# A change to a kernel

A Trainium2 kernel in Tile for eight cores. Each change is traced through the code before it is run; then its result is given, and at the end why.

## The inputs

From the reference program:

~~~python
D_MODEL = 1024
BATCH = 1
SEQ = 1024
DEPTH = 1
MEM_LEN = 256
C_CONV = D_MODEL
CONV_WIDTH = 31
SB_HEADS = 16
SB_HEAD_DIM = D_MODEL // SB_HEADS
D_ATT = SB_HEADS * SB_HEAD_DIM
N_BRANCHES = 2
D_IN = 2 * C_CONV + 3 * D_ATT + N_BRANCHES * D_MODEL
Q_BLOCK = 128
XA_HEADS = 4
XA_HEAD_DIM = D_MODEL // XA_HEADS
PEER_HEADS = 8
PEER_KEYS = 128
PEER_EXPERTS = PEER_KEYS * PEER_KEYS
PEER_QDIM = 256
PEER_HALF = PEER_QDIM // 2
PEER_TOPK = 16
TOK_BLOCK = 128
EPS = 1e-6
kernel_name = "hybrid_conv_stickbreak_peer_block"
_drawn_inputs = setup_float32
def setup_float32(seed: int = 0) -> dict:
    key = jax.random.key(0)
    ks = jax.random.split(key, 26)
    def nrm(k, shape, scale):
        return jax.random.normal(k, shape, jnp.float32) * scale
    def gain(k, shape):
        return 1.0 + 0.01 * jax.random.normal(k, shape, jnp.float32)
    L = DEPTH
    return {
        "x": nrm(ks[0], (BATCH, SEQ, D_MODEL), 1.0),
        "mem": nrm(ks[1], (BATCH, MEM_LEN, D_MODEL), 1.0),
        "norm_mix_g": gain(ks[2], (L, D_MODEL)),
        "w_in": nrm(ks[3], (L, D_MODEL, D_IN), D_MODEL ** -0.5),
        "b_gate": nrm(ks[4], (L, N_BRANCHES * D_MODEL), 0.1),
        "conv_dw_w": nrm(ks[5], (L, CONV_WIDTH, C_CONV), CONV_WIDTH ** -0.5),
        "conv_dw_b": nrm(ks[6], (L, C_CONV), 0.02),
        "conv_ln_g": gain(ks[7], (L, C_CONV)),
        "conv_ln_b": nrm(ks[8], (L, C_CONV), 0.02),
        "w_conv_out": nrm(ks[9], (L, C_CONV, D_MODEL), C_CONV ** -0.5),
        "w_attn_out": nrm(ks[10], (L, D_ATT, D_MODEL), D_ATT ** -0.5),
        "w_out": nrm(ks[11], (L, D_MODEL, D_MODEL), D_MODEL ** -0.5),
        "norm_xattn_g": gain(ks[12], (L, D_MODEL)),
        "norm_mem_g": gain(ks[13], (L, D_MODEL)),
        "w_xq": nrm(ks[14], (L, D_MODEL, D_MODEL), D_MODEL ** -0.5),
        "w_xkv": nrm(ks[15], (L, D_MODEL, 2 * D_MODEL), D_MODEL ** -0.5),
        "w_xo": nrm(ks[16], (L, D_MODEL, D_MODEL), D_MODEL ** -0.5),
        "norm_ffn_g": gain(ks[17], (L, D_MODEL)),
        "w_peer_q": nrm(ks[18], (L, D_MODEL, PEER_HEADS * PEER_QDIM), D_MODEL ** -0.5),
        "peer_sub_keys": nrm(ks[19], (L, 2, PEER_KEYS, PEER_HALF), PEER_HALF ** -0.5),
        "peer_u": nrm(ks[20], (L, PEER_EXPERTS, D_MODEL), D_MODEL ** -0.5),
        "peer_v": nrm(ks[21], (L, PEER_EXPERTS, D_MODEL), PEER_HEADS ** -0.5),
        "norm_final_g": gain(ks[22], (D_MODEL,)),
    }
def setup_float32(seed=0):
    import zlib
    import numpy as np
    out = dict(_drawn_inputs(seed))
    spreads = {}
    factors = {'norm_mix_g': 4.025,
     'conv_ln_g': 5.307,
     'conv_ln_b': 3.843,
     'norm_xattn_g': 8.0,
     'norm_mem_g': 8.0,
     'norm_ffn_g': 26.352,
     'norm_final_g': 31.792}
    for name, (base, spread) in spreads.items():
        noise = np.random.default_rng([zlib.crc32(name.encode()), seed]).standard_normal(out[name].shape)
        drawn = base * np.exp(spread * noise) if base else spread * noise
        out[name] = __import__('jax').numpy.asarray(drawn.astype(out[name].dtype))
    for name, factor in factors.items():
        out[name] = (out[name] * factor).astype(out[name].dtype)
    return out
def setup_inputs():
    return {k: jnp.asarray(v).astype(jnp.bfloat16) for k, v in setup_float32(0).items()}
~~~

## The kernel

This version passes the check below. Parts that the changes do not touch are left out, as marked.

~~~python
import random
import concourse.bass as bass
from concourse import mybir
from concourse.masks import make_identity
DT = mybir.dt
F32, BF, HF = DT.float32, DT.bfloat16, DT.float16
AL = mybir.AluOpType
AF = mybir.ActivationFunctionType
AX = mybir.AxisListType
RG = [list(range(8))]
CORES = ("core_a", "core_b", "hbm")
EPS = 1e-6
_DBG = None
def input_shard_spec():
    return {
        "conv_dw_w": (None, None, CORES),
        "conv_dw_b": (None, CORES),
        "peer_u": (None, CORES, None),
        "peer_v": (None, CORES, None),
    }
NPE, NPO = 13, 6
LIFE = {
    "xn": (16384, 0, 0), "xh": (16384, 0, 4), "xl": (16384, 0, 2),
    "wq": (2048, 0, 1), "wk": (2048, 0, 1), "wv": (2048, 0, 2),
    "wa": (2048, 0, 1), "wg": (2048, 0, 1), "wc": (2048, 0, 4), "wt": (2048, 0, 4),
    "rbc": (4096, 0, 4), "diag": (NPE * 256, 0, 3),
    "memn": (4096, 2, 6), "wxk": (2048, 2, 6), "wxv": (2048, 2, 6),
    "m0": (4096, 5, 5), "m1": (4096, 5, 5), "mh": (4096, 5, 6), "ml": (4096, 5, 6), "kv32": (2048, 5, 6), "rmb": (1024, 5, 6),
    "kvs": (2048, 5, 9), "kvall": (16384, 6, 9),
    "t0": (4096, 1, 2), "t1": (4096, 1, 2), "t2": (4096, 1, 2),
    "qh": (2048, 1, 4), "ql": (2048, 1, 4), "kh": (2048, 1, 4), "kl": (2048, 1, 4),
    "vh": (2048, 1, 4), "vl": (2048, 1, 4),
    "b0": (4096, 2, 4), "b1": (4096, 2, 4), "c0": (4128, 2, 4), "c1": (4128, 2, 4),
    "w0": (2048, 2, 4), "w1": (2048, 2, 4), "w2": (2048, 2, 4), "w3": (2048, 2, 4),
    "T0": (2048, 2, 4), "T1": (2048, 2, 4),
    "snd2": (12288, 2, 5), "u": (2112, 1, 3), "u32": (4224, 1, 3), "ya": (4096, 1, 3), "yb": (4096, 1, 3), "yc0": (4096, 1, 3), "yc1": (4096, 1, 3),
    "snd1": (4096, 2, 4), "rcv1": (4096, 4, 5), "rcv2": (12288, 5, 8),
    "Wc": (16384, 1, 5), "Wa": (16384, 3, 5), "Wo": (16384, 3, 8),
    "Wxq": (16384, 6, 9), "Wxo": (16384, 7, 10),
    "xo": (2048, 0, 1), "xT": (2048, 1, 8),
    "un4": (2048, 4, 9), "un5": (2048, 4, 9), "un0": (2048, 4, 9), "un1": (2048, 4, 9), "un2": (2048, 4, 9), "un3": (2048, 4, 9),
    "uT": (32768, 5, 13),
    "k0": (4096, 4, 11), "k1": (4096, 4, 11), "k2": (4096, 4, 11), "k3": (4096, 5, 11),
    "ah": (2048, 4, 11), "al": (2048, 4, 11), "bh": (2048, 5, 11), "bl": (2048, 5, 11),
    "x1": (4096, 8, 10), "p": (2048, 9, 10), "pT": (2048, 9, 10),
    "x2": (4096, 10, 18), "h3": (2048, 10, 11), "h3all": (16384, 10, 13),
    "wpo": (4096, 4, 5), "wpT": (4096, 5, 6), "Wps": (4096, 5, 9), "Wpa": (32768, 9, 17),
    "sc": (8192, 11, 12),
    "ge0": (16384, 12, 15), "ge1": (16384, 12, 17),
    "Gs0": (16384, 13, 14), "Gs1": (16384, 13, 14), "Gr0": (16384, 13, 15), "Gr1": (16384, 14, 15),
    "s00": (8192, 15, 16), "r00": (8192, 15, 16), "s10": (4096, 16, 17), "r10": (4096, 16, 17),
    "s20": (2048, 17, 18), "r20": (2048, 17, 18), "s21": (2048, 17, 18), "r21": (2048, 17, 18),
    "cand": (8192, 12, 12), "eq1": (4096, 12, 12), "eq2": (4096, 12, 12),
    "sel": (768, 12, 13), "selT": (1536, 13, 13),
    "oA0": (4096, 13, 13), "oA1": (4096, 13, 13), "oB0": (4096, 13, 13), "oB1": (4096, 13, 13),
    "x30": (2048, 16, 17), "xg0": (2048, 16, 17), "sq0": (1024, 16, 17), "xb0": (1024, 16, 17), "os0": (2048, 16, 17),
    "x31": (1024, 17, 18), "xg1": (1024, 17, 18), "sq1": (512, 17, 18), "xb1": (512, 17, 18), "os1": (2048, 17, 18),
    "x32": (1024, 18, 18), "xg2": (1024, 18, 18), "sq2": (512, 18, 18), "os2": (2048, 18, 18),
    "oa0": (16384, 16, 18), "oa1": (16384, 17, 18), "oa2": (16384, 18, 18),
}
def _pack(order, limit):
    pos = {}
    for n in order:
        sz, s, e = LIFE[n]
        sz = (sz + 31) // 32 * 32
        busy = sorted((pos[m], pos[m] + (LIFE[m][0] + 31) // 32 * 32) for m in pos
                      if not (LIFE[m][2] < s or LIFE[m][1] > e))
        o = 0
        for a, b in busy:
            if o + sz <= a:
# ... lines 71 to 76 left out
def _place(limit):
    rnd = random.Random(1)
    for i in range(4000):
        mag = 0.0 if i == 0 else 0.6
        order = sorted(LIFE, key=lambda n: (-LIFE[n][0] * (1 + (LIFE[n][2] - LIFE[n][1]) / 64) * (1 + mag * rnd.random()),
                                            LIFE[n][1], n))
        pos = _pack(order, limit)
        if pos:
            return pos
    raise AssertionError("SBUF plan does not fit")
def kernel(tc, ins, outs):
    nc = tc.nc
    V, S, G, PE, SY = nc.vector, nc.scalar, nc.gpsimd, nc.tensor, nc.sync
    pid = nc.partition_id()
    pos = _place(192 * 1024)
    def dump(name, ap):
        if _DBG is not None:
            _DBG(tc, name, ap)
    with tc.sbuf_pool(name="cst", bufs=1) as cp, tc.sbuf_pool(name="main", bufs=1) as mp:
        open_, pool = [], {}
        def phase(n):
            while open_:
                open_.pop().__exit__(None, None, None)
            for nm, bufs in ((("sm", 8),) if n == 2 else (("big", 3), ("sm", 2))):
                open_.append(tc.psum_pool(name="%s%d" % (nm, n), bufs=bufs))
                pool[nm] = open_[-1].__enter__()
        phase(1)
        def T(n, shape, dt):
            return mp.tile(shape, dt, name=n + "_t", tag=n, offset=pos[n])
        def big(dt=F32, w=1024):
            return pool["big"].tile([128, w], dt, name="big", tag="big")
        def sm(dt=F32, w=512):
            return pool["sm"].tile([128, w], dt, name="sm", tag="sm")
        def colls(*xs):
            with tc.collective(replica_groups=RG, shared_outs=[x[0] for x in xs], sems=len(xs)) as cc:
                incs = [cc.remote_dma_broadcast_einops(o, i, remote_sem=cc.sems[n], **{kind: pat})
                        for n, (o, i, kind, pat) in enumerate(xs)]
                for n, x in enumerate(xs):
                    cc.wait_inc(cc.sems[n], incs[n], acquire=[x[0]])
        def coll(*x):
            colls(x)
        A2A = "R p S f -> S p R f"
        AG = "R p f -> S p R f"
        def later(a, b):
            tc.add_manual_dep(a.ins, b.ins.name, mybir.DependencyInfo(mybir.DependencyClass.NoSync, mybir.DependencyReason.DATA),
                              reason="activation table order")
        def rsqrt(out, in_, scale=1.0, after=None):
            if after is not None:
                pre = S.preload_act_table_set("natural_log_exp_and_others")
                later(pre, after)
            ln = S.activation(out, in_, AF.Ln, scale=scale, bias=epsT[0:in_.shape[0], :])
            if after is not None:
                later(ln, pre)
            S.activation(out, out, AF.Exp, scale=-0.5)
        def bc(ap, n):
            return ap.unsqueeze(1).to_broadcast([128, n, ap.shape[-1]])
        def bl_(ap, n):
            return ap.unsqueeze(2).to_broadcast([128, ap.shape[1], n])
        xn = T("xn", [128, 8, 1024], BF)
        vn0 = cp.tile([8, 128], BF, name="vn0")
        S.dma_start(out=vn0[:], in_=ins["norm_mix_g"][0].rearrange("(a b) -> a b", b=128))
        xv = ins["x"][0].rearrange("(t p) d -> p t d", p=128)
        for c in range(2):
            for t in range(0, 8, 4):
                SY.dma_start(out=xn[:, t:t + 4, c * 512:c * 512 + 512], in_=xv[:, t:t + 4, c * 512:c * 512 + 512])
        vn = cp.tile([90, 128], BF, name="vn")
        def vrows(r, ap):
            S.dma_start(out=vn[r:r + ap.shape[0], :], in_=ap)
        win = ins["w_in"][0].rearrange("(k p) n -> p k n", p=128)
        def wslice(n, off):
            w = T(n, [128, 8, 128], BF)
            SY.dma_start(out=w[:], in_=win[:, :, bass.ds(pid * 128 + off, 128)])
            return w
        wg = wslice("wg", 1024)
        wa = wslice("wa", 0)
        wq = wslice("wq", 2048)
        wk = wslice("wk", 3072)
        wv = wslice("wv", 4096)
        vrows(0, ins["conv_dw_w"][0])
        vrows(31, ins["conv_dw_b"][:, :])
        vrows(32, ins["b_gate"][:, bass.ds(pid * 128, 128)])
        vrows(33, ins["b_gate"][:, bass.ds(pid * 128 + 1024, 128)])
        vrows(34, ins["norm_mem_g"][0].rearrange("(a b) -> a b", b=128))
        vrows(42, ins["norm_xattn_g"][0].rearrange("(a b) -> a b", b=128))
        vrows(50, ins["norm_ffn_g"][0].rearrange("(a b) -> a b", b=128))
        vrows(58, ins["conv_ln_g"][0].rearrange("(a b) -> a b", b=128))
        vrows(66, ins["conv_ln_b"][0].rearrange("(a b) -> a b", b=128))
        vrows(74, ins["norm_final_g"][:].rearrange("(a b) -> a b", b=128))
        vrows(82, ins["norm_mix_g"][0].rearrange("(a b) -> a b", b=128))
        DWW, DWB, BG0, BG1, GMEM, GXA, GFFN, LNG, LNB, GFIN = 0, 31, 32, 33, 34, 42, 50, 58, 66, 74
        xo = T("xo", [128, 1024], BF)
        SY.dma_start(out=xo[:], in_=ins["x"][0, bass.ds(pid * 128, 128), :])
        wc = wslice("wc", 5120)
        wt = wslice("wt", 6144)
        skn = cp.tile([128, 2, 128], BF, name="skn")
        SY.dma_start(out=skn[:], in_=ins["peer_sub_keys"][0].rearrange("a n c -> n a c"))
        def wfull(n, src):
            w = T(n, [128, 8, 1024], BF)
            SY.dma_start(out=w[:], in_=src.rearrange("(k p) n -> p k n", p=128))
            return w
        idf = cp.tile([128, 128], F32, name="idf")
        make_identity(nc, idf[:])
        idb = cp.tile([128, 128], BF, name="idb")
        V.tensor_copy(idb[:], idf[:])
        idh = cp.tile([128, 128], HF, name="idh")
        V.tensor_copy(idh[:], idf[:])
        onb = cp.tile([128, 128], BF, name="onb")
        V.memset(onb[:], 1.0 / 1024)
        zero = cp.tile([128, 1], F32, name="zero")
        V.memset(zero[:], 0.0)
        epsT = cp.tile([128, 1], F32, name="epsT")
        V.memset(epsT[:], EPS)
        msk = cp.tile([128, 128], BF, name="msk")
        V.memset(msk[:], 0.0)
        G.affine_select(out=msk[:], in_=msk[:], pattern=[[-1, 128]], compare_op=AL.is_gt, fill=-1e30, base=0, channel_multiplier=1)
        ioi = cp.tile([128, 128], DT.int32, name="ioi")
        G.iota(ioi[:], [[1, 128]], base=0, channel_multiplier=0)
        ioh = cp.tile([128, 128], HF, name="ioh")
        V.tensor_copy(ioh[:], ioi[:])
        pv = sm(BF, 1024)
        PE.transpose(pv[:, 0:8], vn0[:, :], idb[0:8, 0:8])
        gmx = cp.tile([128, 8], F32, name="gmx")
        V.tensor_copy(gmx[:], pv[:, 0:8])
        xh = T("xh", [128, 8, 1024], HF)
        xl = T("xl", [128, 8, 1024], HF)
        for k in range(8):
            ps = sm(BF, 1024) if k % 2 else big(BF, 2048)
            for t in range(8):
                PE.transpose(ps[:, t * 128:(t + 1) * 128], xn[:, t, k * 128:(k + 1) * 128], idb[:])
            S.activation(xh[:, k, :], ps[:, 0:1024], AF.Copy, scale=gmx[:, k:k + 1])
            V.scalar_tensor_tensor(xl[:, k, :], ps[:, 0:1024], gmx[:, k:k + 1], xh[:, k, :], AL.mult, AL.subtract)
        ssq = cp.tile([128, 8], F32, name="ssq")
        junk = cp.tile([128, 1024], BF, name="junk")
        for t in range(8):
            sqi = S.activation(junk[:], xn[:, t, :], AF.Square, accum_out=ssq[:, t:t + 1])
        rst = cp.tile([128, 8], F32, name="rst")
        rsqrt(rst[:], ssq[:], 1.0 / 1024, after=sqi)
        def gemm1(w, lo=True):
            ps = big()
            for hf in range(2):
                sl = slice(hf * 512, hf * 512 + 512)
                for k in range(8):
                    PE.matmul(ps[:, sl], w[:, k, :], xh[:, k, sl], start=(k == 0), stop=(k == 7 and not lo))
                    if lo:
                        PE.matmul(ps[:, sl], w[:, k, :], xl[:, k, sl], start=False, stop=(k == 7))
            return ps
        tix = [0]
        def tmp():
            n = "t%d" % (tix[0] % 3)
            tix[0] += 1
            return T(n, [128, 1024], F32)
        psg = gemm1(wg, False)
        psa = gemm1(wa, False)
        def gemm2(w, out):
            ps = big()
            out.append(ps)
            for hf in range(2):
                sl = slice(hf * 512, hf * 512 + 512)
                for k in range(8):
                    PE.matmul(ps[:, sl], w[:, k, :], xh[:, k, sl], start=(k == 0), stop=False)
                    PE.matmul(ps[:, sl], w[:, k, :], xl[:, k, sl], start=False, stop=(k == 7))
                yield
        def hilo(ps, nh, nl, eng):
            q32 = tmp()
            V.tensor_tensor(q32[:], ps[:], rbc[:], AL.mult)
            h = T(nh, [128, 1024], BF)
            S.activation(h[:], q32[:], AF.Copy)
            l = T(nl, [128, 1024], BF)
            eng.tensor_tensor(l[:], q32[:], h[:], AL.subtract)
            return h, l
        def go(g, n=99):
            for _ in range(n):
                if next(g, 0) == 0:
                    return
        def mem_a():
            mh = T("mh", [128, 8, 256], HF)
            ml = T("ml", [128, 8, 256], HF)
            for kk in range(2):
                ps = sm(BF, 1024)
                for k4 in range(4):
                    for a in range(2):
                        k = kk * 4 + k4
                        PE.transpose(ps[:, k4 * 256 + a * 128:k4 * 256 + a * 128 + 128], memn[:, a, k * 128:(k + 1) * 128], idb[:])
                kc = slice(kk * 4, kk * 4 + 4)
                m32 = T("m%d" % kk, [128, 4, 256], F32)
                V.tensor_tensor(m32[:], ps[:].rearrange("p (a b) -> p a b", b=256), bl_(vT[:, GMEM + kk * 4:GMEM + kk * 4 + 4], 256), AL.mult)
                S.activation(mh[:, kc, :], m32[:], AF.Copy)
                G.tensor_tensor(ml[:, kc, :], m32[:], mh[:, kc, :], AL.subtract)
            sm2 = cp.tile([128, 2], F32, name="sm2")
            for a in range(2):
                sqi = S.activation(junk[:], memn[:, a, :], AF.Square, accum_out=sm2[:, a:a + 1])
            rsm = cp.tile([128, 2], F32, name="rsm")
            rsqrt(rsm[:], sm2[:], 1.0 / 1024)
            return mh, ml, rsm
        def mem_b(mh, ml, rsm):
            prm = sm()
            for a in range(2):
                PE.matmul(prm[:, a * 128:(a + 1) * 128], rsm[:, a:a + 1].to_broadcast([128, 128]), idf[:], start=True, stop=True)
            rmb = T("rmb", [128, 256], F32)
            V.tensor_copy(rmb[:], prm[:, 0:256])
            kv32 = T("kv32", [128, 2, 256], F32)
            pk = sm()
            for k in range(8):
                PE.matmul(pk[:, 0:256], wxk[:, k, :], mh[:, k, :], start=(k == 0), stop=False)
                PE.matmul(pk[:, 0:256], wxk[:, k, :], ml[:, k, :], start=False, stop=(k == 7))
            V.tensor_tensor(kv32[:, 0, :], pk[:, 0:256], rmb[:], AL.mult)
            pk2 = sm()
            for a in range(2):
                for k in range(8):
                    PE.matmul(pk2[:, a * 128:(a + 1) * 128], mh[:, k, a * 128:(a + 1) * 128], wxv[:, k, :], start=(k == 0), stop=False)
                    PE.matmul(pk2[:, a * 128:(a + 1) * 128], ml[:, k, a * 128:(a + 1) * 128], wxv[:, k, :], start=False, stop=(k == 7))
            V.tensor_tensor(kv32[:, 1, :].rearrange("p (a b) -> p a b", b=128), pk2[:, 0:256].rearrange("p (a b) -> p a b", b=128),
                            bl_(rsm[:], 128), AL.mult)
            kvs = T("kvs", [128, 1024], BF)
            kvv = kvs[:].rearrange("p (a h n) -> p a h n", a=2, h=2)
            V.tensor_copy(kvv[:, :, 0, :], kv32[:])
            V.tensor_tensor(kvv[:, :, 1, :], kv32[:], kvv[:, :, 0, :], AL.subtract)
            return kvs
        snd1 = T("snd1", [128, 8, 128], F32)
        snd2 = T("snd2", [128, 8, 3, 128], F32)
        def gate(gi, w, col):
            ps = big()
            for hf in range(2):
                sl = slice(hf * 512, hf * 512 + 512)
                for k in range(8):
                    PE.matmul(ps[:, sl], w[:, k, :], xh[:, k, sl], start=(k == 0), stop=(k == 7))
                yield
            o = snd2[:, :, 1 + gi, :]
            V.tensor_tensor(o, ps[:].rearrange("p (a b) -> p a b", b=128), rbc[:].rearrange("p (a b) -> p a b", b=128), AL.mult)
            S.activation(o, o, AF.Sigmoid, bias=vT[:, col:col + 1])
            yield
        vT = cp.tile([128, 90], F32, name="vT")
# ... lines 309 to 314 left out
        def conv_v(j0, j1):
            for j in range(NPE + NPO + j0, min(31, NPE + NPO + j1)):
                wj = vT[:, DWW + j:DWW + j + 1]
                if j == NPE + NPO:
                    V.tensor_scalar(ya[:], u32[:, j:j + 1024], wj, vT[:, DWB:DWB + 1], AL.mult, AL.add)
                else:
                    V.scalar_tensor_tensor(ya[:], u32[:, j:j + 1024], wj, ya[:], AL.mult, AL.add)
        def conv_g(j0, j1):
            for j in range(NPE + j0, min(NPE + NPO, NPE + j1)):
                wj = vT[:, DWW + j:DWW + j + 1]
                if j == NPE:
                    S.activation(yb[:], u32[:, j:j + 1024], AF.Copy, scale=wj)
                else:
                    yc = T("yc%d" % (j % 2), [128, 1024], F32)
                    S.activation(yc[:], u32[:, j:j + 1024], AF.Copy, scale=wj)
                    G.tensor_tensor(yb[:], yb[:], yc[:], AL.add)
        def wp_prep():
            wpT = T("wpT", [128, 2, 1024], BF)
            for g in range(2):
                ps = sm(BF, 1024)
                for k in range(8):
                    PE.transpose(ps[:, k * 128:(k + 1) * 128], wpo[:, k, g * 128:(g + 1) * 128], idb[:])
                S.activation(wpT[:, g, :], ps[:], AF.Copy)
            yield
            Wps = T("Wps", [128, 8, 2, 128], HF)
            for g in range(2):
                for k4 in range(2):
                    ps = sm()
                    for k in range(4):
                        PE.matmul(ps[:, k * 128:(k + 1) * 128], wpT[:, g, (k4 * 4 + k) * 128:(k4 * 4 + k + 1) * 128], skT[:, g, :],
                                  start=True, stop=True)
                    S.activation(Wps[:, k4 * 4:k4 * 4 + 4, g, :], ps[:].rearrange("p (a b) -> p a b", b=128), AF.Copy)
            res.append(Wps)
            yield
        def conv_p(out):
            ps = big()
            out.append(ps)
            for hf in range(2):
                for j in range(NPE):
                    PE.matmul(ps[:, hf * 512:hf * 512 + 512], diag[:, j, :], u[:, j + hf * 512:j + hf * 512 + 512],
                              start=(j == 0), stop=(j == NPE - 1))
                yield
# ... lines 357 to 361 left out
        HS = (slice(0, 64), slice(64, 128))
        def qk(i):
            n = 128 * (i + 1)
            qs = slice(i * 128, i * 128 + 128)
            zs = [big(), big()]
            for c0 in range(0, n, 512):
                c1 = min(n, c0 + 512)
                cs = slice(c0, c1)
                for m, (qq, kk) in enumerate(((qh, kh), (qh, kl), (ql, kh))):
                    for h in range(2):
                        PE.matmul(zs[h][:, cs], qq[HS[h], qs], kk[HS[h], cs], start=(m == 0), stop=(m == 2 and c1 < n))
            for h in range(2):
                PE.matmul(zs[h][:, n - 128:n], idb[:], msk[:], start=False, stop=True)
            return zs
        def sig_b(i, zs):
            n = 128 * (i + 1)
            bs = []
            for h in range(2):
                b = T("b%d" % h, [128, 1024], F32)
                S.activation(b[:, 0:n], zs[h][:, 0:n], AF.Sigmoid, scale=-0.125)
                bs.append(b)
            return bs
        def scan_b(i, bs, eng):
            n = 128 * (i + 1)
            ws = []
            for h in range(2):
                c = cts[h]
                V.tensor_tensor_scan(c[:, 1024 - n:1024][:, ::-1], bs[h][:, 0:n][:, ::-1],
                                     zero[:].to_broadcast([128, n]), 1.0, AL.mult, AL.add)
                w = T("w%d" % (2 * (i % 2) + h), [128, 1024], HF)
                eng.tensor_tensor(w[:, 0:n], c[:, 1025 - n:1025], c[:, 1024 - n:1024], AL.subtract)
                ws.append(w)
            return ws
        def tp_a(i, ws):
            n = 128 * (i + 1)
            wTs = []
            for h in range(2):
                pt = sm(HF, 1024)
                for j in range(i + 1):
                    PE.transpose(pt[:, j * 128:(j + 1) * 128], ws[h][:, j * 128:(j + 1) * 128], idh[:])
                wT = T("T%d" % h, [128, 1024], HF)
                S.activation(wT[:, 0:n], pt[:, 0:n], AF.Copy)
                wTs.append(wT[:])
            return wTs
        def tp_b(i, wTs):
            po = sm()
            for j in range(i + 1):
                for m, vv in enumerate(vhl):
                    for h in range(2):
                        PE.matmul(po[HS[h], 0:128], vv[:, j, HS[h]], wTs[h][:, j * 128:(j + 1) * 128],
                                  start=(j == 0 and m == 0), stop=(j == i and m == 1))
            S.activation(snd2[:, i, 0, :], po[:, 0:128], AF.Copy)
        def qk_s(i):
            n = 128 * (i + 1)
            qs = slice(i * 128, i * 128 + 128)
            z = big()
            for m, (qq, kk) in enumerate(((qh, kh), (qh, kl), (ql, kh))):
                for h in range(2):
                    PE.matmul(z[:, h * 512:h * 512 + n], qq[HS[h], qs], kk[HS[h], 0:n], start=(m == 0), stop=False)
            for h in range(2):
                PE.matmul(z[:, h * 512 + n - 128:h * 512 + n], idb[:], msk[:], start=False, stop=True)
            b = T("b%d" % (i % 2), [128, 2, 512], F32)
            S.activation(b[:, :, 0:n], z[:].rearrange("p (h n) -> p h n", h=2)[:, :, 0:n], AF.Sigmoid, scale=-0.125)
            return b
        def scan_s(i, b):
            n = 128 * (i + 1)
            c = cs_[i % 2]
            for h in range(2):
                V.tensor_tensor_scan(c[:, h, 512 - n:512][:, ::-1], b[:, h, 0:n][:, ::-1],
                                     zero[:].to_broadcast([128, n]), 1.0, AL.mult, AL.add)
            w = T("w%d" % (2 + i % 2), [128, 2, 512], HF)
            V.tensor_tensor(w[:, :, 0:n], c[:, :, 513 - n:513], c[:, :, 512 - n:512], AL.subtract)
            return w
        def tp_s(i, w):
            n = 128 * (i + 1)
            pt = sm(HF, 1024)
            for h in range(2):
                for j in range(i + 1):
                    PE.transpose(pt[:, h * 512 + j * 128:h * 512 + (j + 1) * 128], w[:, h, j * 128:(j + 1) * 128], idh[:])
            wT = T("T%d" % (i % 2), [128, 2, 512], HF)
            S.activation(wT[:, :, 0:n], pt[:].rearrange("p (h n) -> p h n", h=2)[:, :, 0:n], AF.Copy)
            return [wT[:, h, :] for h in range(2)]
        def un_load(e):
            un = T("un%d" % (e % 6), [128, 1024], BF)
            SY.dma_start(out=un[:], in_=ins["peer_u"][0, e * 128:(e + 1) * 128, :])
            return un
        HK = (slice(0, 4), slice(4, 8))
        class Halves:
            def __init__(self, ts):
                self.ts = ts
            def __getitem__(self, c):
                return self.ts[c.start // 4][:].rearrange("p (a b) -> p a b", b=128)
        def gemmT(W, acts, hooks={}):
            out = Halves([sm(), sm()])
            for half in range(2):
                ps = out.ts[half]
                for kc in range(2):
                    if (half, kc) in hooks:
                        hooks[half, kc](out)
                    for d in range(4):
                        ds_ = slice((half * 4 + d) * 128, (half * 4 + d) * 128 + 128)
                        m = [(k, a) for k in range(kc * 4, kc * 4 + 4) for a in acts]
                        for n_, (k, a) in enumerate(m):
                            PE.matmul(ps[:, d * 128:(d + 1) * 128], W[:, k, ds_], a[:, k, :], start=(kc == 0 and d == 0 and n_ == 0),
                                      stop=(kc == 1 and d == 3 and n_ == len(m) - 1))
            return out
        def colsum(ap, ps, sl):
            for k in range(8):
                PE.matmul(ps[:, sl], onb[:], ap[:, k, :], start=(k == 0), stop=(k == 7))
        def r3(ap):
            return ap.rearrange("p (a b) -> p a b", b=128)
        class Split:
            def __init__(self, nh, nl, dt):
                self.h = T(nh, [128, 8, 128], dt)
                self.l = T(nl, [128, 8, 128], dt)
            def put(self, src, k):
                S.activation(self.h[:, k, :], src[:, k, :], AF.Copy)
                V.tensor_tensor(self.l[:, k, :], src[:, k, :], self.h[:, k, :], AL.subtract)
            def both(self):
                return [self.h, self.l]
        def newton_rsqrt(v, n, eng):
            i = cp.tile([128, n], DT.int32, name="nwi", tag="nwi%d" % n)
            y = cp.tile([128, n], F32, name="nwy", tag="nwy%d" % n)
            t = cp.tile([128, n], F32, name="nwt", tag="nwt%d" % n)
            V.tensor_scalar(i[:], v.bitcast(DT.int32), 1, None, AL.logical_shift_right)
            V.tensor_scalar(y[:].bitcast(DT.int32), i[:], -1, 0x5f3759df, AL.mult, AL.add)
            for _ in range(3):
                eng.tensor_scalar(t[:], y[:], y[:], v, AL.mult, AL.mult)
                eng.tensor_scalar(t[:], t[:], -0.5, 1.5, AL.mult, AL.add)
                eng.tensor_tensor(y[:], y[:], t[:], AL.mult)
            return y
        def layer_norm():
            y = rcv1[:]
            ysq = T("k0", [128, 8, 128], BF)
            S.activation(ysq[:], y, AF.Square)
            yh = T("ah", [128, 8, 128], HF)
            V.tensor_copy(yh[:], y)
            yield
            ps = sm()
            for c, src in enumerate((yh, ysq)):
                for k in range(8):
                    PE.matmul(ps[:, c:c + 1], src[:, k, :], onb[:, 0:1], start=(k == 0), stop=(k == 7))
            st = cp.tile([128, 4], F32, name="st")
            V.tensor_copy(st[:, 0:2], ps[:, 0:2])
            V.tensor_scalar(st[:, 2:3], st[:, 0:1], st[:, 0:1], None, AL.mult)
            V.tensor_tensor(st[:, 2:3], st[:, 1:2], st[:, 2:3], AL.subtract)
            V.tensor_scalar(st[:, 2:3], st[:, 2:3], 0.0, EPS, AL.max, AL.add)
            rs = newton_rsqrt(st[:, 2:3], 1, G)
            G.tensor_tensor(st[:, 3:4], st[:, 0:1], rs[:], AL.mult)
            yield
            pr = sm()
            PE.matmul(pr[:, 0:128], rs[:].to_broadcast([128, 128]), idf[:], start=True, stop=True)
            PE.matmul(pr[:, 128:256], st[:, 3:4].to_broadcast([128, 128]), idf[:], start=True, stop=True)
            rb = cp.tile([128, 256], F32, name="lnb")
            S.activation(rb[:], pr[:, 0:256], AF.Copy)
            ycn = T("k1", [128, 8, 128], F32)
            sy = T("k2", [128, 8, 128], F32)
            sp = Split("ah", "al", HF)
            res.append(sp)
            def norm(c):
                G.tensor_tensor(ycn[:, c, :], y[:, c, :], bc(rb[:, 0:128], 4), AL.mult)
                G.tensor_tensor(ycn[:, c, :], ycn[:, c, :], bc(rb[:, 128:256], 4), AL.subtract)
            def aff(c):
                for k in range(c.start, c.stop):
                    V.tensor_scalar(ycn[:, k, :], ycn[:, k, :], vT[:, LNG + k:LNG + k + 1], vT[:, LNB + k:LNB + k + 1], AL.mult, AL.add)
                S.activation(sy[:, c, :], ycn[:, c, :], AF.Sigmoid)
            def silu(c):
                V.tensor_tensor(sp.h[:, c, :], sy[:, c, :], ycn[:, c, :], AL.mult)
                V.tensor_tensor(sy[:, c, :], sy[:, c, :], ycn[:, c, :], AL.mult)
                V.tensor_tensor(sp.l[:, c, :], sy[:, c, :], sp.h[:, c, :], AL.subtract)
            norm(HK[0])
            yield
            aff(HK[0])
            norm(HK[1])
            yield
            aff(HK[1])
            silu(HK[0])
            yield
            silu(HK[1])
            yield
        vhl = []
        def vproj():
            pvv = big()
            for t in range(8):
                sl = slice(t * 128, t * 128 + 128)
                for k in range(8):
                    PE.matmul(pvv[:, sl], xh[:, k, sl], wv[:, k, :], start=(k == 0), stop=False)
                    PE.matmul(pvv[:, sl], xl[:, k, sl], wv[:, k, :], start=False, stop=(k == 7))
                if t % 4 == 3:
                    yield
            v32 = tmp()
            V.tensor_tensor(v32[:].rearrange("p (a b) -> p a b", b=128), pvv[:].rearrange("p (a b) -> p a b", b=128),
                            bl_(rst[:], 128), AL.mult)
            yield
            vh = T("vh", [128, 8, 128], HF)
            S.activation(vh[:].rearrange("p a b -> p (a b)"), v32[:], AF.Copy)
            vl = T("vl", [128, 8, 128], HF)
            G.tensor_tensor(vl[:].rearrange("p a b -> p (a b)"), v32[:], vh[:].rearrange("p a b -> p (a b)"), AL.subtract)
            vhl.extend((vh, vl))
            yield
        memn = T("memn", [128, 2, 1024], BF)
        SY.dma_start(out=memn[:], in_=ins["mem"][0].rearrange("(a p) d -> p a d", p=128))
        wkv_ = ins["w_xkv"][0].rearrange("(k p) n -> p k n", p=128)
        wxk = T("wxk", [128, 8, 128], BF)
        SY.dma_start(out=wxk[:], in_=wkv_[:, :, bass.ds(pid * 128, 128)])
        wxv = T("wxv", [128, 8, 128], BF)
        SY.dma_start(out=wxv[:], in_=wkv_[:, :, bass.ds(pid * 128 + 1024, 128)])
        res = []
        uT = None
        nu = [0]
        def u_prep(n=1, dve=False):
            for _ in range(n):
                e = nu[0]
                nu[0] += 1
                if e >= 16:
                    return
                un = uns[e]
                ps = sm(BF, 1024)
                for k in range(8):
                    PE.transpose(ps[:, k * 128:(k + 1) * 128], un[:, k * 128:(k + 1) * 128], idb[:])
                o = uT[:, :, e * 128:(e + 1) * 128]
                i_ = ps[:].rearrange("p (a b) -> p a b", b=128)
                if dve:
                    V.tensor_copy(o, i_)
                else:
                    S.activation(o, i_, AF.Copy)
                if e + 6 < 16:
                    uns.append(un_load(e + 6))
        def rms_bc(sq, after=None):
            ps = sm()
            colsum(sq[:], ps, slice(0, 128))
            r = cp.tile([128, 128], F32, name="rms", tag="rms")
            rsqrt(r[:], ps[:, 0:128])
            return r
        MAN = {mybir.EngineType.PE, mybir.EngineType.Activation, mybir.EngineType.DVE}
        with tc.manual_schedule(engines=MAN):
            pv = sm(BF, 1024)
            PE.transpose(pv[:, 0:90], vn[:, :], idb[0:90, 0:90])
            V.tensor_copy(vT[:], pv[:, 0:90])
            pq, pk_, psc_ = [], [], []
            gq, gk, cpg, vg = gemm2(wq, pq), gemm2(wk, pk_), conv_p(psc_), vproj()
            g0, g1, ln = gate(0, wc, BG0), gate(1, wt, BG1), layer_norm()
            go(gq, 1)
            for hf in range(2):
                pr = sm()
                for t in range(4):
                    tt = hf * 4 + t
                    PE.matmul(pr[:, t * 128:(t + 1) * 128], rst[:, tt:tt + 1].to_broadcast([128, 128]), idf[:], start=True, stop=True)
                S.activation(rbc[:, hf * 512:hf * 512 + 512], pr[:], AF.Copy)
            for j in range(NPE):
                G.tensor_scalar(diag[:, j, :], idh[:], vT[:, DWW + j:DWW + j + 1], None, AL.mult)
            go(gq)
            tg = tmp()
            V.tensor_tensor(tg[:], psg[:], rbc[:], AL.mult)
            S.activation(tg[:], tg[:], AF.Sigmoid)
            V.tensor_tensor(tg[:], tg[:], rbc[:], AL.mult)
            V.memset(u[:, 0:30], 0.0)
            V.memset(u32[:, 0:30], 0.0)
            V.tensor_tensor(u32[:, 30:1054], psa[:], tg[:], AL.mult)
            S.activation(u[:, 30:1054], u32[:, 30:1054], AF.Copy)
            qh, ql = hilo(pq[0], "qh", "ql", G)
            go(gk)
            Wc = wfull("Wc", ins["w_conv_out"][0])
            conv_v(0, 4)
            conv_g(0, 3)
            ps = sm(BF, 1024)
            for k in range(8):
                PE.transpose(ps[:, k * 128:(k + 1) * 128], xo[:, k * 128:(k + 1) * 128], idb[:])
            xT = T("xT", [128, 1024], BF)
            S.activation(xT[:], ps[:], AF.Copy)
            skT = cp.tile([128, 2, 128], BF, name="skT")
            ps = sm(BF, 1024)
            for a in range(2):
                PE.transpose(ps[:, a * 128:(a + 1) * 128], skn[:, a, :], idb[:])
            kh, kl = hilo(pk_[0], "kh", "kl", V)
            V.tensor_copy(skT[:].rearrange("p a b -> p (a b)"), ps[:, 0:256])
# ... lines 638 to 659 left out
            conv_v(10, 12)
            V.tensor_tensor(ya[:], psc_[0][:], ya[:], AL.add)
            V.tensor_tensor(snd1[:].rearrange("p a b -> p (a b)"), ya[:], yb[:], AL.add)
            tp_b(6, t6)
            w4 = scan_b(4, b4, V)
            rcv1 = T("rcv1", [128, 8, 128], F32)
            coll(rcv1[:], snd1[:], "rearrange", A2A)
            wpo = T("wpo", [128, 8, 256], BF)
            SY.dma_start(out=wpo[:], in_=ins["w_peer_q"][0].rearrange("(k p) n -> p k n", p=128)[:, :, bass.ds(pid * 256, 256)])
            uns = [un_load(e) for e in range(6)]
            go(g0, 1)
# ... lines 671 to 709 left out
            go(ln)
            S.preload_act_table_set("natural_log_exp_and_others")
            spy = res.pop()
            uT = T("uT", [128, 8, 2048], BF)
            u_prep(1, True)
            u_prep(1)
            kvl = []
            sp = Split("bh", "bl", HF)
            def osplit(_):
                for c in HK:
                    sp.put(rcv2[:, :, 0, :], c)
                kvl.append(mem_a())
# ... lines 722 to 727 left out
            def domix(pao, c):
                V.tensor_tensor(mix[:, c, :], pao[c], rcv2[:, c, 2, :], AL.mult)
                V.tensor_tensor(mix[:, c, :], mix[:, c, :], gco[:, c, :], AL.add)
                spm.put(mix, c)
            spm = Split("ah", "al", HF)
# ... lines 733 to 735 left out
            def fill1(_):
                go(wpg, 1)
                kvs.append(mem_b(*kvl[0]))
# ... lines 739 to 742 left out
            def dox1(px, c):
                V.tensor_tensor(x1[:, c, :], px[c], r3(xT[:])[:, c, :], AL.add)
                V.tensor_tensor(xg[:, c, :], x1[:, c, :], bl_(vT[:, GXA:GXA + 8], 128)[:, c, :], AL.mult)
                spx.put(xg, c)
                S.activation(sq[:, c, :], x1[:, c, :], AF.Square)
            px = gemmT(Wo, spm.both(), {(0, 1): fill1, (1, 0): lambda p: dox1(p, HK[0])})
            kvall = T("kvall", [128, 8, 1024], BF)
# ... lines 750 to 760 left out
            def xa_q(p, c):
                V.tensor_tensor(xq[:, c, :], p[c], bc(r1[0][:], 4), AL.mult)
                sp.put(xq, c)
            def mid(p):
                r1.append(rms_bc(sq))
                xa_q(p, HK[0])
# ... lines 767 to 769 left out
            mx = cp.tile([128, 3, 4], F32, name="mx")
# ... lines 771 to 773 left out
            def xa_score(hh):
                o = sc4[hh][:, 0:256]
                for k2 in range(2):
                    k = hh * 2 + k2
                    PE.matmul(o, sp.h[:, k, :], kvall[:, k, 0:256], start=(k2 == 0), stop=False)
                    PE.matmul(o, sp.l[:, k, :], kvall[:, k, 0:256], start=False, stop=False)
                    PE.matmul(o, sp.h[:, k, :], kvall[:, k, 256:512], start=False, stop=(k2 == 1))
            def xa_soft(hh):
                o = sc4[hh][:, 0:256]
                V.tensor_reduce(mx[:, 0, hh:hh + 1], o, AX.X, AL.max)
                V.tensor_scalar(mx[:, 1, hh:hh + 1], mx[:, 0, hh:hh + 1], -1.0 / 16, None, AL.mult)
                S.activation(ex[:, hh, :], o, AF.Exp, scale=1.0 / 16, bias=mx[:, 1, hh:hh + 1], accum_out=mx[:, 2, hh:hh + 1])
            def xa_dg(hh):
                V.reciprocal(mx[:, 2, hh:hh + 1], mx[:, 2, hh:hh + 1])
                V.tensor_scalar(dgs[hh][:], idh[:], mx[:, 2, hh:hh + 1], None, AL.mult)
            def xa_t(hh):
                pt = sm()
                for a in range(2):
                    PE.matmul(pt[:, a * 128:(a + 1) * 128], ex[:, hh, a * 128:(a + 1) * 128], dgs[hh][:], start=True, stop=True)
                V.tensor_copy(pT[:, hh * 2:hh * 2 + 2, :], r3(pt[:, 0:256]))
            def xa_out(hh):
                for d in (2 * hh, 2 * hh + 1):
                    o = pxo.ts[hh // 2][:, d % 4 * 128:(d % 4 + 1) * 128]
                    for a in range(2):
                        PE.matmul(o, kvall[:, d, 512 + a * 128:640 + a * 128], pT[:, hh * 2 + a, :], start=(a == 0), stop=False)
                        PE.matmul(o, kvall[:, d, 768 + a * 128:896 + a * 128], pT[:, hh * 2 + a, :], start=False, stop=(a == 1))
            sc4 = psc + [None, None]
            dgs = [cp.tile([128, 128], HF, name="dg%d" % hh) for hh in range(4)]
# ... lines 802 to 833 left out
            def dox2(p, c):
                V.tensor_tensor(x2[:, c, :], p[c], x1[:, c, :], AL.add)
                S.activation(sq[:, c, :], x2[:, c, :], AF.Square)
                V.tensor_tensor(xg[:, c, :], x2[:, c, :], bl_(vT[:, GFFN:GFFN + 8], 128)[:, c, :], AL.mult)
                S.activation(xgh[:, c, :], xg[:, c, :], AF.Copy)
# ... lines 839 to 851 left out
            r2t = cp.tile([128, 1], F32, name="r2t")
# ... lines 853 to 863 left out
        SY.dma_start(out=Vw[:], in_=ins["peer_v"][0].rearrange("(e p) d -> p e d", p=128))
        ge = [T("ge%d" % h, [128, 16, 512], BF) for h in range(2)]
        def a_unit(n):
            h, e = n // 8, n % 8 * 2
            ps = big()
            for e2 in range(2):
                for k in range(8):
                    PE.matmul(ps[:, e2 * 512:e2 * 512 + 512], uT[:, k, (e + e2) * 128:(e + e2 + 1) * 128],
                              h3all[:, :, k, h * 64:h * 64 + 64], start=(k == 0), stop=(k == 7))
            S.activation(ge[h][:, e:e + 2, :].rearrange("p e t -> p (e t)"), ps[:], AF.Gelu_apprx_tanh)
        NA = 9
        for n in range(NA):
            a_unit(n)
        TV = cp.tile([128, 16, 16], F32, name="TV")
        TI = cp.tile([128, 16, 16], DT.uint32, name="TI")
# ... lines 879 to 884 left out
        TF = cp.tile([128, 16, 16], HF, name="TF")
# ... lines 886 to 891 left out
        BV = cp.tile([128, 8, 16], F32, name="BV")
        BI = cp.tile([128, 8, 16], DT.uint32, name="BI")
# ... lines 894 to 900 left out
        AR = cp.tile([128, 8, 16], DT.uint32, name="AR")
        BR = cp.tile([128, 8, 16], DT.uint32, name="BR")
# ... lines 903 to 906 left out
        for a, rk in enumerate((AR, BR)):
            rp = cp.tile([128, 128, 2], HF, name="rp%d" % a)
# ... lines 909 to 918 left out
        gt = cp.tile([128, 8, 16], F32, name="gt")
        V.tensor_tensor(gt[:], BV[:], BV[:, :, 0:1].to_broadcast([128, 8, 16]), AL.subtract)
        S.activation(gt[:], gt[:], AF.Exp)
        gs = cp.tile([128, 8], F32, name="gs")
# ... lines 923 to 926 left out
        ps = sm(HF, 1024)
# ... lines 928 to 933 left out
        NT = 16
# ... lines 935 to 940 left out
            def row(a):
                return selT[:, a * 128 + t0:a * 128 + t0 + NT, :].unsqueeze(2).to_broadcast(b4)
# ... lines 943 to 956 left out
        def g_coll(h):
            g = T("Gr%d" % h, [128, 8, 16, 64], HF)
            coll(g[:].rearrange("p r i t -> p r (i t)"), Gs[h][:].rearrange("p (s i) t -> p s (i t)", s=8), "rearrange", A2A)
            Gr.append(g)
# ... lines 961 to 971 left out
        def weigh(h):
            for e in range(0, 16, 4):
                o = ge[h][:, e:e + 4, :].rearrange("p e (r t) -> p e r t", r=8)
                V.tensor_tensor(o, o, Gr[h][:, :, e:e + 4, :].rearrange("p r e t -> p e r t"), AL.mult)
        PARTS = ((0, 0, 64), (1, 0, 32), (1, 32, 32))
# ... lines 977 to 1001 left out
        def share(p, osb):
            h, t0, nt = PARTS[p]
            oall = T("oa%d" % p, [nt, 8, 1024], BF)
            coll(oall[:], osb[:], "repeat", AG)
            SY.dma_start(out=outs[0][0].rearrange("(r p) d -> p r d", r=8)[h * 64 + t0:h * 64 + t0 + nt], in_=oall[:])
        def finish(p):
# ... lines 1008 to 1020 left out
            fb = cp.tile([128, 64], F32, name="fb%d" % p)
# ... lines 1022 to 1033 left out
        def finish_last(p):
# ... lines 1035 to 1051 left out
            f1 = cp.tile([64, 1], F32, name="f1")
# ... lines 1053 to 1061 left out
        with tc.manual_schedule(engines={mybir.EngineType.PE, mybir.EngineType.Activation, mybir.EngineType.DVE}):
# ... lines 1063 to 1084 left out
~~~

## The check

Each version is built for the chip and then run in the instruction-level simulator with its race detector on. The run must end, and the outputs must be finite and agree with the reference within bounds. A version can fail by a data race, a semaphore race, a deadlock, NaN or inf, wrong values, a read of memory that it has not written, or a refusal by the build. The simulator fills memory that was never written with NaN and refuses most reads of bytes that still belong to an earlier tile. Tile gives a tile its slot at its first write; tiles of one tag take their slots in the order in which the code first writes them, while other ready work may be reordered; a deadlock over slots is found when the kernel is built. The race detector takes semaphore waits and drains, with what follows from them, as order. Queue order serves between TensorE's matmuls and transposes, except in the row-tile case below; on another engine it does not order a compute instruction's write after an earlier compute instruction's read, whatever the distance. It also counts as data races, when nothing orders them, two engines on one PSUM bank and 32-partition quadrant, reads included; two matmuls from different row tiles of one tiling mode into one bank and quadrant; and two Pool instructions in which different Q7 cores both read or both write the same 16 partitions, the cores being counted from each operand's start partition. A wait on an engine's compute instruction covers its earlier compute instructions. Most reads of SBUF or PSUM bytes last written under another tensor's name are refused, padding included.

## Change 1, to the kernel above

~~~diff
--- before.py
+++ after.py
@@ -1,3 +1,4 @@
+import logging; logging.disable(logging.INFO)
 import random
 import concourse.bass as bass
 from concourse import mybir
@@ -136,18 +137,20 @@
         vn0 = cp.tile([8, 128], BF, name="vn0")
         S.dma_start(out=vn0[:], in_=ins["norm_mix_g"][0].rearrange("(a b) -> a b", b=128))
         xv = ins["x"][0].rearrange("(t p) d -> p t d", p=128)
-        for c in range(2):
+        def xload(c):
             for t in range(0, 8, 4):
                 SY.dma_start(out=xn[:, t:t + 4, c * 512:c * 512 + 512], in_=xv[:, t:t + 4, c * 512:c * 512 + 512])
+        xload(0)
         vn = cp.tile([90, 128], BF, name="vn")
         def vrows(r, ap):
-            S.dma_start(out=vn[r:r + ap.shape[0], :], in_=ap)
+            SY.dma_start(out=vn[r:r + ap.shape[0], :], in_=ap)
         win = ins["w_in"][0].rearrange("(k p) n -> p k n", p=128)
         def wslice(n, off):
             w = T(n, [128, 8, 128], BF)
             SY.dma_start(out=w[:], in_=win[:, :, bass.ds(pid * 128 + off, 128)])
             return w
         wg = wslice("wg", 1024)
+        xload(1)
         wa = wslice("wa", 0)
         wq = wslice("wq", 2048)
         wk = wslice("wk", 3072)
@@ -193,40 +196,60 @@
         G.iota(ioi[:], [[1, 128]], base=0, channel_multiplier=0)
         ioh = cp.tile([128, 128], HF, name="ioh")
         V.tensor_copy(ioh[:], ioi[:])
-        pv = sm(BF, 1024)
-        PE.transpose(pv[:, 0:8], vn0[:, :], idb[0:8, 0:8])
-        gmx = cp.tile([128, 8], F32, name="gmx")
-        V.tensor_copy(gmx[:], pv[:, 0:8])
-        xh = T("xh", [128, 8, 1024], HF)
-        xl = T("xl", [128, 8, 1024], HF)
-        for k in range(8):
-            ps = sm(BF, 1024) if k % 2 else big(BF, 2048)
-            for t in range(8):
-                PE.transpose(ps[:, t * 128:(t + 1) * 128], xn[:, t, k * 128:(k + 1) * 128], idb[:])
-            S.activation(xh[:, k, :], ps[:, 0:1024], AF.Copy, scale=gmx[:, k:k + 1])
-            V.scalar_tensor_tensor(xl[:, k, :], ps[:, 0:1024], gmx[:, k:k + 1], xh[:, k, :], AL.mult, AL.subtract)
-        ssq = cp.tile([128, 8], F32, name="ssq")
-        junk = cp.tile([128, 1024], BF, name="junk")
-        for t in range(8):
-            sqi = S.activation(junk[:], xn[:, t, :], AF.Square, accum_out=ssq[:, t:t + 1])
-        rst = cp.tile([128, 8], F32, name="rst")
-        rsqrt(rst[:], ssq[:], 1.0 / 1024, after=sqi)
-        def gemm1(w, lo=True):
-            ps = big()
-            for hf in range(2):
-                sl = slice(hf * 512, hf * 512 + 512)
-                for k in range(8):
-                    PE.matmul(ps[:, sl], w[:, k, :], xh[:, k, sl], start=(k == 0), stop=(k == 7 and not lo))
-                    if lo:
-                        PE.matmul(ps[:, sl], w[:, k, :], xl[:, k, sl], start=False, stop=(k == 7))
-            return ps
         tix = [0]
         def tmp():
             n = "t%d" % (tix[0] % 3)
             tix[0] += 1
             return T(n, [128, 1024], F32)
-        psg = gemm1(wg, False)
-        psa = gemm1(wa, False)
+        MAN = {mybir.EngineType.PE, mybir.EngineType.Activation, mybir.EngineType.DVE}
+        xh = T("xh", [128, 8, 1024], HF)
+        xl = T("xl", [128, 8, 1024], HF)
+        psg, psa = big(), big()
+        gmx = cp.tile([128, 8], F32, name="gmx")
+        ssq = cp.tile([128, 8], F32, name="ssq")
+        junk = cp.tile([128, 1024], BF, name="junk")
+        rst = cp.tile([128, 8], F32, name="rst")
+        def xk(k):
+            ps = sm(BF, 1024) if k % 3 else big(BF, 2048)
+            for t in range(8):
+                PE.transpose(ps[:, t * 128:(t + 1) * 128], xn[:, t, k * 128:(k + 1) * 128], idb[:])
+            S.activation(xh[:, k, :], ps[:, 0:1024], AF.Copy, scale=gmx[:, k:k + 1])
+            V.scalar_tensor_tensor(xl[:, k, :], ps[:, 0:1024], gmx[:, k:k + 1], xh[:, k, :], AL.mult, AL.subtract)
+        def glu(w, ps, k):
+            for hf in range(2):
+                sl = slice(hf * 512, hf * 512 + 512)
+                PE.matmul(ps[:, sl], w[:, k, :], xh[:, k, sl], start=(k == 0), stop=(k == 7))
+        with tc.manual_schedule(engines=MAN):
+            S.preload_act_table_set("natural_log_exp_and_others")
+            pv = sm(BF, 1024)
+            PE.transpose(pv[:, 0:8], vn0[:, :], idb[0:8, 0:8])
+            V.tensor_copy(gmx[:], pv[:, 0:8])
+            for k in range(4):
+                xk(k)
+            for k in range(3):
+                glu(wg, psg, k)
+            xk(4)
+            glu(wg, psg, 3)
+            xk(5)
+            for k in range(2):
+                glu(wa, psa, k)
+            xk(6)
+            for k in range(2, 4):
+                glu(wa, psa, k)
+            glu(wg, psg, 4)
+            xk(7)
+            glu(wa, psa, 4)
+            for k in range(5, 8):
+                glu(wg, psg, k)
+                glu(wa, psa, k)
+            junk2 = cp.tile([128, 1024], BF, name="junk2")
+            for t in range(8):
+                if t % 2:
+                    V.tensor_tensor_reduce(junk2[:], xn[:, t, :], xn[:, t, :], 1.0, 0.0, AL.mult, AL.add, ssq[:, t:t + 1])
+                else:
+                    S.activation(junk[:], xn[:, t, :], AF.Square, accum_out=ssq[:, t:t + 1])
+            rsqrt(rst[:], ssq[:], 1.0 / 1024)
+            S.preload_act_table_set("sigmoid_and_others")
         def gemm2(w, out):
             ps = big()
             out.append(ps)
@@ -593,15 +616,14 @@
             r = cp.tile([128, 128], F32, name="rms", tag="rms")
             rsqrt(r[:], ps[:, 0:128])
             return r
-        MAN = {mybir.EngineType.PE, mybir.EngineType.Activation, mybir.EngineType.DVE}
         with tc.manual_schedule(engines=MAN):
-            pv = sm(BF, 1024)
-            PE.transpose(pv[:, 0:90], vn[:, :], idb[0:90, 0:90])
-            V.tensor_copy(vT[:], pv[:, 0:90])
             pq, pk_, psc_ = [], [], []
             gq, gk, cpg, vg = gemm2(wq, pq), gemm2(wk, pk_), conv_p(psc_), vproj()
             g0, g1, ln = gate(0, wc, BG0), gate(1, wt, BG1), layer_norm()
             go(gq, 1)
+            pv = sm(BF, 1024)
+            PE.transpose(pv[:, 0:90], vn[:, :], idb[0:90, 0:90])
+            V.tensor_copy(vT[:], pv[:, 0:90])
             for hf in range(2):
                 pr = sm()
                 for t in range(4):
~~~

### Trace

1. The hunks in the diff's order.
 - `import logging; logging.disable(logging.INFO)`: host only.
 - `xload(0)` and `xload(1)` split the load of `xn` by column half, with `wg` between them; `vrows` moves from the S queue to SY.
 - The prologue moves into a `manual_schedule` block. `psg, psa = big(), big()` are declared early; `xk(k)` takes `big` for k = 0, 3, 6 and `sm` for 1, 2, 4, 5, 7; `gemm1` becomes `glu`, interleaved over k.
 - Half of the square sums move to `V.tensor_tensor_reduce`, with a new `junk2` in pool `cst`.
 - `rsqrt` loses `after`; two table preloads are placed by hand.
 - `MAN` moves up, and the `vT` transpose moves behind `go(gq, 1)`.

2. `xn` load. `xload(0)` writes columns 0..511 for t = 0..3 and 4..7; `xload(1)` writes columns 512..1023. Together they cover what the old loop covered. `xk(0)` reads columns 0..127, `xk(3)` reads 384..511, and `xk(4)` starts at 512. Tile adds the completion waits. The square sums read whole rows after both halves. Nothing is unwritten.

3. `vrows` on SY. The eleven calls fill rows 0..89 without a gap: 31, 1, 1, 1, then seven blocks of 8. `vn` is read only by `PE.transpose(pv[:, 0:90], vn[:, :], idb[0:90, 0:90])`. The queue changes, but no byte does. Could SY block in front of a waiter? `memn` and `Wc`, which may need old slots, still come after all these loads, so no new cycle appears.

4. `gmx`. `vn0` is transposed first, into `pv` (`sm` tile 1), and copied to `gmx` before `xk(0)`. Both `S.activation(xh...)` and the V op read `gmx` afterwards. V takes one PSUM tensor and one SBUF tensor plus a pointer scalar, which is legal.

5. `sm` slots, two of one bank each. First writes: `pv`, `xk(1)`, `xk(2)`, `xk(4)`, `xk(5)`, `xk(7)`. `xk(2)` needs `pv` released, which is the `gmx` copy, earlier on V. `xk(4)` needs the S and V reads of `xk(1)`, both earlier in code. Each later one needs reads that precede it in every manual order. No cycle.

6. `big` slots, three of two banks each. Does declaring `psg, psa` first take two slots? A slot is given at the first write, so the order is `xk(0)`, `xk(3)`, `psg`, `psa`, `xk(6)`, `pq`. `psa` takes the slot of `xk(0)`, and `xk(6)` that of `xk(3)`, both already read. `pq` (`go(gq, 1)`) takes the slot of `xk(6)`. `pk_` is first written at `go(gk)`, after `V.tensor_tensor(tg[:], psg[:], rbc[:], AL.mult)` in code, so `psg` frees one; `psa` is freed by the `u32` product. The PE work ahead of `go(gk)` (`pq`, `pr`) does not wait on `pk_`. Closed.

7. Accumulation with interleaved groups. `glu` sets `start` at k = 0 on each 512-column half, each a whole 2 KiB bank. Four groups are open in four banks, with transposes between them in other banks. The Trainium skill (PSUM) has `first_mm` clear only the bank holding the output, so no open group loses its bits.
 Order for `wg`: 0, 1, 2, 3, 4, 5, 6, 7. For `wa`: 0, 1, 2, 3, 4, 5, 6, 7. Each k appears once, after its `xk(k)`; `stop` falls at 7. `xk` writes 1024 bf16 values, one bank, even in a `big` tile.
 PE writing one bank while S and V read another is no collision. S and V both read the bank of one `xk`, but V also reads the `xh[:, k, :]` that S writes, so the two are ordered.

8. Square sums. For t = 0, 2, 4, 6 S writes `ssq[:, t:t+1]` with `accum_out`; for odd t V writes it. The arguments `1.0, 0.0, AL.mult, AL.add` give the sum of x·x times 1 plus 0, the same quantity. The inputs are two SBUF reads from partition 0, one quadrant, so the two-quadrant hang does not apply. `junk2` is overwritten in turn by V alone and `junk` by S alone, and Tile orders these writes. The accumulator is F32; only the scratch output is BF. The positional signature of the builder is not printed, so it stays a small risk. `ssq` is read by Ln after all eight writes, on true dependencies.

9. Activation tables. The first preload comes before the Copy and Square work, then Ln and Exp, which share `natural_log_exp_and_others`. Then `sigmoid_and_others` precedes the Copy of `rbc` and the Sigmoid of `tg`. The Trainium skill (ScalarE) says copy sits in every set and that the back end puts a load before any activation that needs one. Square's membership is not listed there, but the latter rule covers it.

10. `vT` moved. Its first printed reader in the block is `G.tensor_scalar(diag[:, j, :], idh[:], vT...)`, after the copy in code; `go(gq, 1)` reads only `wq`, `xh`, `xl`. `pv` and the two `pr` tiles rotate through `sm`, each read before the third is written. Lines 309 to 314 are left out and are not judged.

11. Memory reuse. `xn` has life (0,0), and `t0`, `u`, `Wc` may lie over it. Its last read, the square sums, still comes before the first write of those in code. Tile's releases carry the waits.

12. Space. `junk2` adds 2048 bytes to `cst`. The printed `cst` tiles, padded to 32 bytes:
 - from `vn0` to `ioh`, the early constants, 3392;
 - `gmx`, `ssq`, `junk`, `rst`, 2144, giving 5536;
 - `sm2`, `rsm`, `vT`, `skT`, 960, giving 6496;
 - the Newton tiles for n = 1, `st`, `lnb`, `rms`, 1664, giving 8160;
 - `mx`, four `dg`, `r2t`, 1120, giving 9280;
 - `TV`, `TI`, `TF`, 2560, giving 11840;
 - `BV`, `BI`, `AR`, `BR`, two `rp`, `gt`, `gs`, 3616, giving 15456;
 - two `fb` and `f1`, 544, giving 16000.
 With `junk2` this is 18048. The Trainium skill (SBUF) gives about 208 KiB usable, 212992 bytes, which leaves 194944 for `main`. `_place(192 * 1024)` only bounds `main` at 196608. The largest live set is life 5: 191488 bytes from the table. So `main` ends between 191488 and 196608; up to 194944 it fits, above that it is over by at most 1664 bytes. Which end applies depends on the packing, and `_pack` is partly left out.

13. Weighing. Slots, accumulation, dependencies and values all close. The riskiest new access is `psa`'s first write, into the old bank pair of `xk(0)`; it closes by the S and V reads in `xk`, earlier in every manual order. The open point is the 2048 bytes of `junk2` against a margin that the printed lines do not fix; a refusal for space is possible but not shown. The forecast is a pass, with refusal by the build as the main alternative.

Verdict before the run: it passes the check (chance of passing: 66 in 100).

### Result

The version was refused by the build.

~~~text
ValueError: Not enough space for pool "main" with 192 kb per partition, max_allocated=0 in MemoryType.SB. There was 190.21875 kb per partition left
Pool allocated at kernel.py:112
~~~

## Trying a fix

Step 12 found this: `main` asks for 192 kb, while 190.21875 kb, 194784 bytes, is left, so 1824 are missing. The 2048 bytes of `junk2` in `cst` cause it. `rbc`'s 4096 bytes in `main`, unused until `rst` is known, can serve as scratch.

~~~diff
--- before.py
+++ after.py
@@ -243,5 +243,5 @@
                 glu(wg, psg, k)
                 glu(wa, psa, k)
-            junk2 = cp.tile([128, 1024], BF, name="junk2")
+            junk2 = T("rbc", [128, 1024], BF)
             for t in range(8):
                 if t % 2:
~~~

Without `junk2`, 196832 bytes are left for the 196608 of `main`, 224 to spare, and `_place` is unchanged. The first printed write of `rbc` follows the matmuls on `rst`, hence every square sum, so its slot wait closes no cycle; both halves are rewritten before a read. The new risk is the unprinted creation of `rbc`, likely in lines 309 to 314, or a simulator fault that the refusal hid, such as the semantics of `tensor_tensor_reduce`. Chance of passing: 84 in 100.

The patched version passed the check.

The run confirms that with the scratch in `rbc`'s bytes both pools fit, and the simulator check passes; the patched version was not run on a chip. The patch cures the fault and keeps the split of the square sums. That `rbc` is unused until `rst` is known rests partly on left-out lines; its first printed write already waits for `rst`. `junk` could also serve, with waits between S and V; that was not run. The words "Step 12 found this" say too much: step 12 found that space might be short, and the exact request of 192 kb and the space left come from the build's message.

## Why change 1 failed

Both pools are open together for the whole kernel, so the reservation for `main` must fit beside everything in `cst`. The `with` line that opens them and the build's message give this rule. `LIFE` lets tiles share bytes only inside `main`; a tile of `cst` with a name or tag of its own adds its full size. Before the change, the smaller `cst` left slightly more than `main` asks for.

On a chip. The build refuses this version, so no program exists and nothing reaches a chip.

The trace in hindsight. Step 12 reached the right place but left the outcome open. Its sentence "`_place(192 * 1024)` only bounds `main` at 196608" is true of the limit, and its range started at 191488. That lower end is the sum of live sizes, which assumes a packing without gaps. In the printed lines `_place` returns the first order for which `_pack(order, limit)` succeeds and seeks nothing smaller, so the end nearer the limit deserved the weight.

The step's own numbers then gave the answer: 196608 + 18048 = 214656, or 1664 over 212992, while the same sum without `junk2` is 384 under. Step 13 set this aside as "possible but not shown". The `cst` total of 18048 recounts correctly over the printed tiles; the build's figure implies 160 bytes more, if usable space is exactly 212992. The step's "up to 194944 it fits" and "over by at most 1664 bytes" are therefore also off by those 160 bytes.

The risk that step 8 saw in the positional arguments of `tensor_tensor_reduce` did not come true: the patched version keeps the call's arguments and passes.

To carry over. When a change adds a tile to a pool that shares SBUF with a pool planned up to a fixed limit, add the new tile to the other pool's bytes and test that sum against usable space with the planned pool at the highest end of its placed tiles, not at its largest live sum. Where that end is not known, only the full limit shows that the sum fits; a sum over it is a risk of refusal, not proof.
